# A change to a kernel

A Trainium2 kernel in Tile for eight cores. Each change is traced through the code before it is run; then its result is given, and at the end why.

## The inputs

From the reference program:

~~~python
D_MODEL = 2048
BATCH = 1
SEQ = 256
DEPTH = 2
HEAD_DIM = 128
BRANCH_HEADS = 4
BRANCH_WIDTH = BRANCH_HEADS * HEAD_DIM
N_BRANCH = 4
A_KV_HEADS = 2
A_HALF_WINDOW = 128
B_WIN_ROWS = 8
B_WIN_COLS = 16
C_PATTERNS = ((128, 1), (512, 4), (2048, 16))
C_GROUPS = len(C_PATTERNS)
C_KV_HEADS = BRANCH_HEADS
D_KV_HEADS = 2
GRID_W = 64
ROPE_THETA = 10000.0
Q_BLOCK = 128
NORM_EPS = 1e-6
F32 = jnp.float32
IN_SPLITS = (
    BRANCH_WIDTH, A_KV_HEADS * HEAD_DIM, A_KV_HEADS * HEAD_DIM, BRANCH_WIDTH,
    BRANCH_WIDTH, BRANCH_WIDTH, BRANCH_WIDTH, BRANCH_WIDTH,
    C_GROUPS * BRANCH_WIDTH, C_KV_HEADS * HEAD_DIM, C_KV_HEADS * HEAD_DIM, BRANCH_WIDTH,
    BRANCH_WIDTH, D_KV_HEADS * HEAD_DIM, D_KV_HEADS * HEAD_DIM, BRANCH_WIDTH,
    N_BRANCH * D_MODEL,
)
IN_WIDTH = sum(IN_SPLITS)
IN_OFFSETS = tuple(int(o) for o in np.cumsum(IN_SPLITS)[:-1])
kernel_name = 'hybrid_gated_four_mixer_encoder'
_drawn_inputs = setup_float32
def setup_float32(seed: int = 0) -> dict:
    key = jax.random.key(0)
    ks = jax.random.split(key, 11)
    nrm = jax.random.normal
    return {
        'x': nrm(ks[0], (BATCH, SEQ, D_MODEL), F32),
        'norm_g': 1.0 + 0.02 * nrm(ks[1], (DEPTH, D_MODEL), F32),
        'w_in': nrm(ks[2], (DEPTH, D_MODEL, IN_WIDTH), F32) * D_MODEL ** -0.5,
        'gate_b': 0.1 * nrm(ks[3], (DEPTH, N_BRANCH, D_MODEL), F32),
        'a_sink': 0.5 * nrm(ks[4], (DEPTH, BRANCH_HEADS), F32),
        'b_rpb': 0.1 * nrm(ks[5], (DEPTH, BRANCH_HEADS, 2 * B_WIN_ROWS - 1, 2 * B_WIN_COLS - 1), F32),
        'd_q_norm': 1.0 + 0.02 * nrm(ks[6], (DEPTH, HEAD_DIM), F32),
        'd_k_norm': 1.0 + 0.02 * nrm(ks[7], (DEPTH, HEAD_DIM), F32),
        'w_branch': nrm(ks[8], (DEPTH, N_BRANCH, BRANCH_WIDTH, D_MODEL), F32) * BRANCH_WIDTH ** -0.5,
        'w_out': nrm(ks[9], (DEPTH, D_MODEL, D_MODEL), F32) * D_MODEL ** -0.5,
        'final_norm_g': 1.0 + 0.02 * nrm(ks[10], (D_MODEL,), F32),
    }
def setup_float32(seed=0):
    import zlib
    import numpy as np
    out = dict(_drawn_inputs(seed))
    spreads = {}
    factors = {'norm_g': 8.0,
     'gate_b': 8.0,
     'a_sink': 8.0,
     'b_rpb': 6.749,
     'd_q_norm': 8.0,
     'd_k_norm': 8.0,
     'final_norm_g': 2.865}
    for name, (base, spread) in spreads.items():
        noise = np.random.default_rng([zlib.crc32(name.encode()), seed]).standard_normal(out[name].shape)
        drawn = base * np.exp(spread * noise) if base else spread * noise
        out[name] = __import__('jax').numpy.asarray(drawn.astype(out[name].dtype))
    for name, factor in factors.items():
        out[name] = (out[name] * factor).astype(out[name].dtype)
    return out
def setup_inputs():
    return {k: jnp.asarray(v).astype(jnp.bfloat16) for k, v in setup_float32(0).items()}
~~~

## The kernel

This version passes the check below. Parts that the changes do not touch are left out, as marked.

~~~python
import ml_dtypes
import numpy as np
import concourse.bass as bass
import concourse.tile as tile
from concourse import mybir
BF = mybir.dt.bfloat16
F16 = mybir.dt.float16
F32 = mybir.dt.float32
AF = mybir.ActivationFunctionType
ALU = mybir.AluOpType
AX = mybir.AxisListType
GROUP = [list(range(8))]
# ... lines 13 to 23 left out
def _tables():
# ... lines 25 to 50 left out
    cs = np.clip(t % 64 - 8, 0, 64 - 16)
    col = t % 64
# ... lines 53 to 79 left out
def kernel(tc, ins, outs):
    nc = tc.nc
    x, w_in = ins["x"], ins["w_in"]
    V, S, P, T, Q = nc.vector, nc.scalar, nc.gpsimd, nc.tensor, nc.sync
# ... lines 84 to 93 left out
    dd = Q.snap((pid // 6) * 6656)
    own = Q.snap(pid * 256)
    ctb = Q.snap(t128 + 3584)
    def pick(c_off, t2_off):
        return Q.snap(c_off * not2 + t2_off * is2)
    import contextlib
    with contextlib.ExitStack() as st:
        cst = st.enter_context(tc.sbuf_pool(name="cst", bufs=1))
        wpl = st.enter_context(tc.sbuf_pool(name="wpl", bufs=1))
        wk = st.enter_context(tc.sbuf_pool(name="wk", bufs=2))
        psp = st.enter_context(tc.psum_pool(name="psp", bufs=4))
        psa = st.enter_context(tc.psum_pool(name="psa", bufs=4))
        def pj(shape=(128, 256), dt=F32, name="pj"):
            t = psp.tile([128, 512], dt, name=name, tag="pj")
            return t[:, 0:256] if len(shape) == 2 else t[:].rearrange("p (a f) -> p a f", a=2)
        def pa(shape=(128, 512), dt=F32, name="pa"):
            return psa.tile(list(shape), dt, name=name, tag="pa")
        idb = cst.tile([128, 128], BF, name="idb")
        S.dma_start(out=idb[:], in_=eye_d[:, :])
        vg = cst.tile([16, 128], BF, name="vg")
        Q.dma_start(out=vg[:], in_=ins["norm_g"][0].rearrange("(k p) -> k p", p=128))
        ones = cst.tile([128, 128], F32, name="ones")
# ... lines 116 to 129 stand in the diff
        def pace(d):
            for other in ([loads[-2]] if len(loads) >= 2 else []) + ([gate_on[0]] if gate_on[0] is not None else []):
                tc.add_manual_dep(d.ins, other.ins.name,
                                  mybir.DependencyInfo(mybir.DependencyClass.Sync, mybir.DependencyReason.DATA),
                                  reason="pace")
            loads.append(d)
        def fetch(w, c, src, h, paced):
            d = Q.dma_start(out=w[:, h, :, c], in_=src.rearrange("(r e p) c -> e p r c", e=2, p=128)[h])
            if paced:
                pace(d)
        def load_unit(l, key, off, paced=True):
            w = wpl.tile([128, 2, 8, 128], BF, name=f"w{key}{l}", tag="wu", bufs=6)
            for e in range(2):
                fetch(w, slice(0, 128), w_in[l, :, bass.ds(off, 128)], e, paced)
            W[l, key] = w
        def load_pair(l, key, off, paced=True):
            w = wpl.tile([128, 2, 8, 256], BF, name=f"w{key}{l}", tag="wp", bufs=6)
            for e in range(2):
                fetch(w, slice(0, 256), w_in[l, :, bass.ds(off, 256)], e, paced)
            W[l, key] = w
        def load_two(l, key, off0, off1, paced=True):
            w = wpl.tile([128, 2, 8, 256], BF, name=f"w{key}{l}", tag="wp", bufs=6)
            for i, o in enumerate((off0, off1)):
                for e in range(2):
                    fetch(w, slice(i * 128, (i + 1) * 128), w_in[l, :, bass.ds(o, 128)], e, paced)
            W[l, key] = w
        offs = {}
        offs["q0"] = pick(ctb, dd + p128 * 2)
        offs["k0"] = pick(ctb + 1536, dd + p128 + 512)
        offs["q1"] = pick(ctb + 512, dd + p128 * 2 + 128)
        offs["q2"] = pick(ctb + 1024, t128 + 1536)
        offs["k1"] = pick(t128 + 3072, t128 + 2048)
        offs["v0"] = pick(ctb + 2048, dd + p128 + 768)
        offs["v1"] = pick(Q.snap(((pid % 4) // 2) * 6656) + p128 * 2 + 1152, t128 + 2560)
        offs["z"] = pick(ctb + 2560, dd + p128 * 2 + 1024)
        for n in range(4):
            offs["g", n] = Q.snap(own + (8192 + n * 2048))
        def load_w_rest(l):
            wb = wpl.tile([128, 16, 256], BF, name=f"wb{l}", tag="wp", bufs=6)
            wbv = ins["w_branch"][l].rearrange("n (m p) d -> p (n m) d", p=128)
            for e in range(2):
                pace(Q.dma_start(out=wb[:, e * 8:e * 8 + 8], in_=wbv[:, e * 8:e * 8 + 8]))
            W[l, "wb"] = wb
            wo = wpl.tile([128, 2, 8, 256], BF, name=f"wo{l}", tag="wp", bufs=6)
# ... lines 174 to 180 stand in the diff
        S.dma_start(out=vr[20:22, :], in_=ins["d_k_norm"][:, :])
        Q.dma_start(out=vr[16:18, :], in_=ins["norm_g"][1, bass.ds(own, 256)].rearrange("(k p) -> k p", p=128))
        load_unit(0, "k1", offs["k1"], False)
# ... lines 184 to 213 stand in the diff
        ones16 = cst.tile([128, 128], F16, name="ones16")
        V.memset(ones16[:], 256.0)
        idf = tab[:, 1280:1408]
        perm = [tab[:, 0:128], tab[:, 128:256]]
        idh = cst.tile([128, 128], F16, name="idh")
        V.tensor_copy(out=idh[:], in_=idf)
        idr = cst.tile([128, 128], BF, name="idr")
        V.tensor_copy(out=idr[:], in_=tab[:, 1416:1544])
        perm16 = cst.tile([128, 2, 128], F16, name="perm16")
        V.tensor_copy(out=perm16[:], in_=tab[:, 0:256].rearrange("p (a q) -> p a q", a=2))
        id5 = cst.tile([128, 128], F32, name="id5")
        P.tensor_scalar(id5[:], idf, 1.0 / 32, None, ALU.mult)
        col = lambda c: tab[:, 1408 + c:1409 + c]
        gbh = cst.tile([128, 16], F32, name="gbh")
        P.tensor_scalar(gbh[:], vc[:, 16:32], -1.0, None, ALU.mult)
        g1s = cst.tile([128, 2], F32, name="g1s")
        P.tensor_scalar(g1s[:], vc[:, 32:34], 1.0 / 16, None, ALU.mult)
        for key in ("q2",):
            load_unit(0, key, offs[key], False)
        load_two(0, "v", offs["v0"], offs["v1"], False)
        msk = cst.tile([128, 3, 2, 256], BF, name="msk")
        Q.dma_start(out=msk[:], in_=mask_d[bass.ds(pid, 1)].rearrange("o p s b k -> (o p) s b k"))
        rpb = ins["b_rpb"]
        bias = []
        for l in range(2):
            br = cst.tile([128, 2, 4, 64], BF, name=f"br{l}")
            for r in range(4):
                src = bass.AP(rpb.tensor if hasattr(rpb, "tensor") else rpb,
                              Q.snap((pid % 4) * 465 + (l * 1860 + (7 - r) * 31 + 15 - 63)),
                              [[1, 64], [31, 4], [1, 64]])
                Q.dma_start(out=br[(r % 2) * 64:(r % 2) * 64 + 64, r // 2], in_=src)
            bias.append(br)
        skr = cst.tile([128, 2, 2], BF, name="skr")
        Q.dma_start(out=skr[:], in_=bass.AP(ins["a_sink"].tensor if hasattr(ins["a_sink"], "tensor") else ins["a_sink"],
                                            Q.snap((pid % 2) * 2), [[0, 128], [4, 2], [1, 2]]))
        xo = cst.tile([128, 2, 256], BF, name="xo")
        Q.dma_start(out=xo[:], in_=xv[:, :, bass.ds(own, 256)])
        gfb = cst.tile([128, 256], BF, name="gfb")
        Q.dma_start(out=gfb[:], in_=ins["final_norm_g"][:].rearrange("(o d) -> o d", o=1).broadcast_to([128, 256]))
        load_unit(0, "z", offs["z"])
# ... lines 254 to 261 stand in the diff
        for l in range(2):
            sk = cst.tile([128, 3, 2], F32, name=f"sk{l}")
            V.memset(sk[:], NEG)
            for s in range(2):
                for b in range(2):
                    V.tensor_scalar(sk[:, s, b:b + 1], skr[:, l, s:s + 1], col(5), col(6), ALU.mult, ALU.add)
            nsk = cst.tile([128, 3, 2], F32, name=f"nsk{l}")
            V.tensor_scalar(nsk[:], sk[:], -1.0, None, ALU.mult)
            sink.append((sk, nsk))
            mb = cst.tile([128, 2, 256], BF, name=f"mb{l}")
            P.tensor_scalar(mb[:], bias[l][:].rearrange("p b j k -> p b (j k)"), col(7), None, ALU.mult)
            P.tensor_tensor(out=mb[:], in0=mb[:], in1=msk[:, 2], op=ALU.add)
            m2.append(mb)
            gq = cst.tile([128, 2], F32, name=f"gq{l}")
            for a, r in enumerate((34 + l, 36 + l)):
                V.tensor_scalar(gq[:, a:a + 1], vc[:, r:r + 1], col(3), col(4), ALU.mult, ALU.add)
            gp_ps = pa([128, 2], name="gp")
            T.matmul(gp_ps[:], lhsT=perm[0], rhs=gq[:], start=True, stop=True)
            gp = cst.tile([128, 2], F32, name=f"gpp{l}")
            V.tensor_copy(out=gp[:], in_=gp_ps[:])
            gqs.append((gq, gp))
# ... lines 283 to 289 left out
            tabs = cst.tile([128, 4, 256], F32, name=f"rt{l}", tag="rt")
# ... lines 291 to 295 left out
        xoT = cst.tile([128, 2, 256], BF, name="xoT")
        xog = cst.tile([128, 2, 256], F32, name="xog", tag="jx")
        def residual():
            xo_ps = pa([128, 2, 256], BF, name="xops")
            for eb in range(2):
                for b in range(2):
                    T.transpose(xo_ps[:, eb, b * 128:(b + 1) * 128], xo[:, b, eb * 128:(eb + 1) * 128], idb[:])
            V.tensor_copy(out=xoT[:], in_=xo_ps[:])
            for eb in range(2):
                P.tensor_scalar(xog[:, eb], xoT[:, eb], g1s[:, eb:eb + 1], None, ALU.mult)
        def make_rstd(ss, scale, l):
            ms = wk.tile([128, 2], F32, name=f"ms{l}", tag="ms_", bufs=1)
            V.tensor_scalar(ms[:], ss, 1.0 / (2048 * scale), EPS / scale, ALU.mult, ALU.add)
            dg = wk.tile([128, 2, 128], F32, name=f"dg{l}", tag="dg_", bufs=1)
            for b in range(2):
                V.tensor_scalar(dg[:, b], idf, ms[:, b:b + 1], None, ALU.mult)
            rp = pa([128, 256], name="rp")
            T.matmul(rp[:], lhsT=ones[:], rhs=dg[:].rearrange("p b q -> p (b q)"), start=True, stop=True)
            R = wk.tile([128, 256], F32, name=f"R{l}", tag="R_", bufs=1)
            S.activation(R[:], rp[:], AF.Ln)
            S.activation(R[:], R[:], AF.Exp, scale=-0.5)
            Ri = wk.tile([128, 256], F32, name=f"Ri{l}", tag="R2_", bufs=1)
            V.tensor_scalar(Ri[:], rp[:], col(1), None, ALU.mult)
            rc = wk.tile([128, 2], F32, name=f"rc{l}", tag="rc_", bufs=1)
            S.activation(rc[:], ms[:], AF.Ln)
            S.activation(rc[:], rc[:], AF.Exp, scale=-0.5)
            return rc, R, Ri
        def gather(cc, i, ev, send, pat):
            inc = cc.remote_dma_broadcast_einops(ev, send, remote_sem=cc.sems[i], repeat=pat)
            return lambda: cc.wait_inc(cc.sems[i], inc, acquire=[ev])
        def layer(l, hT, hL, hB, rstd, xres, cc, ev1, ev2, evx):
            lo = hL is not None
            QD = F32 if l == 0 else F16
            UD = F32 if l == 0 else F16
            SD = F16 if l == 0 else BF
            one_ = ones16 if l == 0 else onesb
            order = [*range(0, 16, 2), *range(1, 16, 2)] if l == 0 else list(range(16))
            sk, nsk = sink[l]
            def part(ps, w, h, src, c0=0, lo=False):
                for k in order[8 * h:8 * h + 8]:
                    T.matmul(ps, lhsT=w[:, k % 2, k // 2, c0:c0 + 128], rhs=src(k), start=(k == order[0] and src is hT),
                             stop=(k == order[-1] and (src is hL or not lo)))
            def unit(ps, w, c0, lo=False):
                for h in range(2):
                    for src in ((hT, hL) if lo else (hT,)):
                        part(ps, w, h, src, c0, lo)
            def new():
                return pj([128, 256], name="u")
            def rope_a(ps, key, kind):
                U = wk.tile([128, 256], UD, name=f"U{key}", tag="U", bufs=3)
# ... lines 346 to 352 stand in the diff
                U, sq = us
                _, R, Ri = rstd()
                pp = pa([128, 512], name="pp")
                sel = 0 if kind < 2 else 1
                if kind < 2:
                    T.matmul(pp[:, 256:512], lhsT=one_[:], rhs=sq[:], start=True, stop=True)
                T.matmul(pp[:, 0:256], lhsT=perm[sel] if l == 0 else perm16[:, sel], rhs=U[:], start=True, stop=True)
                if kind < 2:
                    ct, sn = tq[l][:, 2 * kind], tq[l][:, 2 * kind + 1]
                    rf = wk.tile([128, 256], F32, name=f"rf{key}", tag="rf", bufs=2)
                    V.scalar_tensor_tensor(rf[:], pp[:, 256:512], col(0), Ri[:], ALU.mult, ALU.add)
                    S.activation(rf[:], rf[:], AF.Ln)
                    S.activation(rf[:], rf[:], AF.Exp, scale=-0.5)
# ... lines 366 to 368 left out
                t1 = wk.tile([128, 256], F32, name=f"t1{key}", tag="t1", bufs=2)
                t2 = wk.tile([128, 256], F32, name=f"t2{key}", tag="t2", bufs=2)
                P.tensor_tensor(out=t1[:], in0=U[:], in1=ct, op=ALU.mult)
                V.tensor_tensor(out=t2[:], in0=pp[:, 0:256], in1=sn, op=ALU.mult)
                V.tensor_tensor(out=t1[:], in0=t1[:], in1=t2[:], op=ALU.add)
                o = wk.tile([128, 256], QD, name=f"r{key}{l}", tag=f"r{key}", bufs=1)
                if other is None:
                    V.scalar_tensor_tensor(o[:], t1[:], scale, rf[:], ALU.mult, ALU.mult)
                else:
                    V.tensor_tensor(out=t1[:], in0=t1[:], in1=rf[:], op=ALU.mult)
                    V.scalar_tensor_tensor(o[:], t1[:], col(7), other[:], ALU.mult, ALU.add)
# ... lines 380 to 382 left out
            Pm = wk.tile([128, 3, 2, 256], F16, name=f"P{l}", tag="P", bufs=1)
            def scores(j, q, k):
                sp = pa([128, 2, 256], name="sp")
                mk = msk[:, j] if j < 2 else m2[l][:]
                for b in range(2):
                    T.matmul(sp[:, b], lhsT=(idb if j < 2 else idr)[:], rhs=mk[:, b], start=True, stop=False)
                    T.matmul(sp[:, b], lhsT=q[:, b * 128:(b + 1) * 128], rhs=k[:], start=False, stop=True)
                V.tensor_reduce(nm[:, j], sp[:], AX.X, ALU.max, negate=True)
                V.tensor_tensor(out=nm[:, j], in0=nm[:, j], in1=nsk[:, j], op=ALU.min)
                for b in range(2):
                    S.activation(Pm[:, j, b], sp[:, b], AF.Exp, bias=nm[:, j, b:b + 1], accum_out=ls[:, j, b:b + 1])
            zr = wk.tile([128, 3, 256], F32, name=f"zr{l}", tag="zr", bufs=1)
# ... lines 395 to 401 stand in the diff
            fv = wk.tile([128, 2, 128], F16, name=f"fv{l}", tag="fv", bufs=1)
            def vproj(b):
                rc = rstd()[0]
                ps = new()
                for k in order:
                    T.matmul(ps[:], lhsT=hB(k, b), rhs=W[l, "v"][:, k % 2, k // 2], start=(k == order[0]), stop=(k == order[-1]))
                S.activation(vv[:, b], ps[:].rearrange("p (s d) -> p s d", s=2), AF.Copy, scale=rc[:, b:b + 1])
# ... lines 409 to 421 stand in the diff
                gr = wk.tile([128, 2, 256], F32, name="gr", tag="gr", bufs=2)[:, :, 0:w_]
                V.tensor_tensor(out=gr, in0=ps[:, :, 0:w_], in1=rstd()[1][:, o_:o_ + w_].rearrange("p (o f) -> p o f", o=1).broadcast_to([128, 2, w_]), op=ALU.mult)
                for db in range(2):
                    c = l * 8 + n * 2 + db
                    S.activation(gr[:, db], gr[:, db], AF.Exp, scale=-1.0, bias=gbh[:, c:c + 1])
                return gr
            def gate_2(n, gr, b=None):
                V.tensor_scalar(gr, gr, 2.0 ** 60, None, ALU.min)
                S.activation(gr, gr, AF.Ln, bias=1.0)
                w_ = 256 if b is None else 128
# ... lines 432 to 449 stand in the diff
                            for k in order:
# ... lines 451 to 459 stand in the diff
                V.tensor_tensor(out=zr[:, 2], in0=pk1[:], in1=R[:], op=ALU.mult)
                ck = wk.tile([128, 256], F32, name="ck", tag="ck", bufs=1)
                S.activation(ck[:], rk0[:], AF.Copy, scale=col(2))
                pq2 = new()
                unit(pq2[:], W[l, "q2"], 0, lo)
                uq2 = rope_a(pq2, "q2", 2)
# ... lines 466 to 482 stand in the diff
                V.tensor_tensor(out=c1[:], in0=nm[:, 0], in1=nm[:, 1], op=ALU.min)
                V.tensor_tensor(out=c1[:], in0=c1[:], in1=nm[:, 2], op=ALU.min)
                e1 = wk.tile([128, 3, 2], F32, name=f"e1{l}", bufs=1)
                es = wk.tile([128, 3, 2], F32, name=f"es{l}", bufs=1)
                V.tensor_tensor(out=nM[:], in0=c1[:].rearrange("p (o b) -> p o b", o=1).broadcast_to([128, 3, 2]), in1=nm[:], op=ALU.subtract)
                S.activation(e1[:], nM[:], AF.Exp, scale=col(2))
# ... lines 489 to 496 left out
                V.tensor_tensor(out=LL[:], in0=ts[:].rearrange("p (o b) -> p o b", o=1).broadcast_to([128, 3, 2]), in1=tt[:], op=ALU.subtract)
                V.scalar_tensor_tensor(LL[:], LL[:], col(2), tt[:], ALU.mult, ALU.add)
                V.tensor_tensor(out=LL[:], in0=LL[:], in1=es[:], op=ALU.add)
                V.reciprocal(out=LL[:], in_=LL[:])
# ... lines 501 to 507 stand in the diff
                g1 = gate_mm(1, dbs=(0,))
                szT = pa([128, 256], name="szT")
                for b in range(2):
                    T.matmul(szT[:, b * 128:(b + 1) * 128], lhsT=szt[:, b], rhs=idh[:], start=True, stop=True)
                szc = wk.tile([128, 256], F32, name=f"szc{l}", tag="szc", bufs=1)
                S.activation(szc[:], szT[:], AF.Copy, scale=col(2))
                pts = []
                for j in range(3):
# ... lines 516 to 518 left out
                    pt = pa([128, 2, 256], name="pt")
                    for kb in range(2):
                        for b in range(2):
                            T.matmul(pt[:, kb, b * 128:(b + 1) * 128], lhsT=Pm[:, j, b, kb * 128:(kb + 1) * 128], rhs=D[:, b], start=True, stop=True)
# ... lines 523 to 525 left out
                    else:
                        S.activation(s_[:], pt[:], AF.Copy)
                    pts.append(s_)
                gate_mm(1, ps=g1, dbs=(1,))
                send1 = wk.tile([128, 3, 256], F16, name=f"send1{l}", tag="send1", bufs=1)
                for j in range(3):
                    yp = pa([128, 256], name="yp")
                    terms = [(vv[:, :, 0], 0), (fv, 1), (fv, 2)] if j == 0 else [(vv[:, :, j - 1], j)]
                    mms = [(t_, pi, kb) for (t_, pi) in terms for kb in range(2)]
                    for i_, (t_, pi, kb) in enumerate(mms):
                        T.matmul(yp[:], lhsT=t_[:, kb], rhs=pts[pi][:, kb], start=(i_ == 0), stop=(i_ == len(mms) - 1))
                    if j == 0:
                        V.scalar_tensor_tensor(send1[:, 0], yp[:], 1.0 / 32, sz0[:], ALU.mult, ALU.mult)
                    else:
                        V.scalar_tensor_tensor(send1[:, j], yp[:], nc32[:], (szc if j == 1 else szx)[:], ALU.mult, ALU.add)
                gate_2(0, gate_1(0, g0))
                gather(cc, 0, ev1[:], send1[:], "R p a f -> S p R a f")()
            yzb = wk.tile([128, 4, 2, 256], F16, name=f"yzb{l}", tag="yzb", bufs=1)
            wb = W[l, "wb"]
            send2 = [wk.tile([128, 2, 128], F16, name=f"send2{b}{l}", tag=f"send2{b}", bufs=1) for b in range(2)]
            def yz(n, m, b):
                bs = slice(b * 128, (b + 1) * 128)
                if n == 2:
                    return ev1[:, m, 0, bs]
                if n == 1:
                    return yzb[:, m, 1, bs]
                r_ = (0 if n == 0 else 2) + m // 2
                return yzb[:, r_, 0, bs] if m % 2 else ev1[:, 4 + r_, 0, bs]
# ... lines 554 to 560 stand in the diff
                    out[n] = ps
                return out
            def branch_mul(b, n, ps):
                gate = tg[3, b][:] if n == 3 else tg[n, None][:, :, b * 128:(b + 1) * 128]
# ... lines 565 to 571 left out
            def branch(b, g3):
                gr3 = gate_1(3, g3, b)
                ps = branch_mm(b)
                a = branch_mul(b, 2, ps[2])
                c = branch_mul(b, 0, ps[0])
                gate_2(3, gr3, b)
                a = add(a, c)
                a = add(a, branch_mul(b, 1, ps[1]))
                add(a, branch_mul(b, 3, ps[3]), send2[b])
            with tc.manual_schedule(engines={mybir.EngineType.PE, mybir.EngineType.DVE}):
                gr1 = gate_1(1, g1)
                gate_2(1, gr1)
# ... lines 584 to 594 stand in the diff
            wo = W[l, "wo"]
            if l == 0:
                x1 = cst.tile([128, 2, 256], F32, name="x1")
                s3 = cst.tile([128, 2, 130], F32, name="s3")
                sp = pa([128, 2], name="ssp")
                for b in range(2):
                    bs = slice(b * 128, (b + 1) * 128)
                    ps = new()
                    for eb in range(2):
# ... lines 604 to 610 stand in the diff
                            d_ = V.scalar_tensor_tensor(s3[:, b, eb * 64:(eb + 1) * 64].bitcast(F16), ps[:, es_], g2s[:, eb:eb + 1], xog[:, eb, bs], ALU.mult, ALU.add)
                        return d_
# ... lines 613 to 619 stand in the diff
                        s3_end = message()
                    for eb in range(2):
                        T.matmul(sp[:, b:b + 1], lhsT=sqx[:, eb], rhs=ones[:, 0:1], start=(eb == 0), stop=(eb == 1))
                V.tensor_copy(out=s3[:, 1, 128:130], in_=sp[:])
                gate_on[0] = s3_end
                load_unit(1, "q2", offs["q2"])
                load_two(1, "v", offs["v0"], offs["v1"])
                wait_b = gather(cc, 4, evx[:, 1], s3[:, 1], "R p f -> S p R f")
                wait_a()
                wait_b()
                return x1
            s4 = [cst.tile([128, 129], F32, name=f"s4{b}") for b in range(2)]
            waits = []
            for b in range(2):
                ps = new()
                for k in range(16):
                    T.matmul(ps[:], lhsT=ev2[b][:, k // 2, k % 2], rhs=wo[:, k % 2, k // 2], start=(k == 0), stop=(k == 15), skip_group_check=True)
                    if k == 0:
# ... lines 638 to 649 stand in the diff
        ev1, ev2 = bufs12(0)
# ... lines 651 to 657 stand in the diff
            load_pair(1, f"g{n}", offs["g", n])
        load_w_rest(1)
        ev3h = ev3[:].bitcast(F16)
        r1 = []
        def rstd1():
            if not r1:
                ss1 = cst.tile([128, 2], F32, name="ss1")
                V.tensor_reduce(ss1[:], ev3[:, 1, :, 128:130].rearrange("p r b -> p b r"), AX.X, ALU.add)
                r1.append(make_rstd(ss1[:], 256.0, 1))
            return r1[0]
        ev1, ev2 = bufs12(1)
        ev4 = [cst.tile([128, 8, 129], F32, name=f"ev4{b}", tag=f"hl{b}") for b in range(2)]
        with tc.collective(replica_groups=GROUP, shared_outs=[ev1[:], ev2[0][:], ev2[1][:], ev4[0][:], ev4[1][:]], sems=5) as cc:
            layer(1, lambda k: ev3h[:, :, k // 2, (k % 2) * 128:(k % 2) * 128 + 128], None,
                  lambda k, b: ev3h[:, b, k // 2, (k % 2) * 128:(k % 2) * 128 + 128], rstd1, x1, cc, ev1, ev2, ev4)
        ob = cst.tile([128, 2, 2048], BF, name="ob", tag="big8")
        epsf = cst.tile([128, 1], F32, name="epsf")
        V.memset(epsf[:], EPS / 256)
        ov = outs[0][0].rearrange("(b p) d -> p b d", p=128)
        for b in range(2):
            ev4h = ev4[b][:].bitcast(F16)
            ss2 = wk.tile([128, 1], F32, name="ss2", tag="ss2", bufs=2)
            rcf = wk.tile([128, 1], F32, name="rcf", tag="rcf", bufs=2)
            V.tensor_reduce(ss2[:], ev4[b][:, :, 128:129].rearrange("p r o -> p o r"), AX.X, ALU.add)
            S.activation(rcf[:], ss2[:], AF.Ln, scale=1.0 / (2048 * 256), bias=epsf[:])
# ... lines 683 to 690 stand in the diff
~~~

## The check

Each version is built for the chip and then run in the instruction-level simulator with its race detector on. The run must end, and the outputs must be finite and agree with the reference within bounds. A version can fail by a data race, a semaphore race, a deadlock, NaN or inf, wrong values, a read of memory that it has not written, or a refusal by the build. The simulator fills memory that was never written with NaN and refuses most reads of bytes that still belong to an earlier tile. Tile gives a tile its slot at its first write; tiles of one tag take their slots in the order in which the code first writes them, while other ready work may be reordered; a deadlock over slots is found when the kernel is built. The race detector takes semaphore waits and drains, with what follows from them, as order. Queue order serves between TensorE's matmuls and transposes, except in the row-tile case below; on another engine it does not order a compute instruction's write after an earlier compute instruction's read, whatever the distance. It also counts as data races, when nothing orders them, two engines on one PSUM bank and 32-partition quadrant, reads included; two matmuls from different row tiles of one tiling mode into one bank and quadrant; and two Pool instructions in which different Q7 cores both read or both write the same 16 partitions, the cores being counted from each operand's start partition. A wait on an engine's compute instruction covers its earlier compute instructions. Most reads of SBUF or PSUM bytes last written under another tensor's name are refused, padding included.

## Change 1, to the kernel above

~~~diff
--- before.py
+++ after.py
@@ -116,14 +116,9 @@
         onesb = cst.tile([128, 128], BF, name="onesb")
         V.memset(onesb[:], 1.0)
         V.memset(ones[:], 1.0)
-        warm = pj(name="warm")
-        for i in range(40):
-            T.matmul(warm[:, 0:128], lhsT=onesb[:], rhs=onesb[:], start=True, stop=True)
         vr = cst.tile([40, 128], BF, name="vr")
         xs = cst.tile([128, 2, 2048], BF, name="xs", tag="big8")
         xv = x[0].rearrange("(b p) d -> p b d", p=128)
-        for c in range(4):
-            Q.dma_start(out=xs[:, :, c * 512:(c + 1) * 512], in_=xv[:, :, c * 512:(c + 1) * 512])
         W = {}
         loads = []
         gate_on = [None]
@@ -174,7 +169,14 @@
             for e in range(2):
                 fetch(wo, slice(0, 256), ins["w_out"][l], e, True)
             W[l, "wo"] = wo
-        for key in ("q0", "k0", "q1"):
+        def load_x(c):
+            Q.dma_start(out=xs[:, :, c * 512:(c + 1) * 512], in_=xv[:, :, c * 512:(c + 1) * 512])
+        W[0, "q0"] = wpl.tile([128, 2, 8, 128], BF, name="wq00", tag="wu", bufs=6)
+        for h in range(2):
+            load_x(2 * h)
+            load_x(2 * h + 1)
+            fetch(W[0, "q0"], slice(0, 128), w_in[0, :, bass.ds(offs["q0"], 128)], h, False)
+        for key in ("k0", "q1"):
             load_unit(0, key, offs[key], False)
         S.dma_start(out=vr[0:16, :], in_=ins["gate_b"][:, :, :].rearrange("l n (b p) -> (l n b) p", p=128))
         S.dma_start(out=vr[18:20, :], in_=ins["d_q_norm"][:, :])
@@ -184,30 +186,35 @@
         tab = cst.tile([128, 1544], F32, name="tab")
         Q.dma_start(out=tab[:], in_=tab_d[bass.ds(pid, 1)].rearrange("o p w -> (o p) w"))
         vc = cst.tile([128, 40], F32, name="vc")
-        gT = pj(dt=BF, name="gT")[:, 0:16]
-        T.transpose(gT, vg[:], idb[0:16, 0:16])
-        g0c = cst.tile([128, 16], F32, name="g0c")
-        V.tensor_copy(out=g0c[:], in_=gT)
         hh = [cst.tile([128, 8, 256], F16, name=f"hh{i}", tag=f"hh{i}") for i in range(2)]
         hl = [cst.tile([128, 8, 256], F16, name=f"hl{i}", tag=f"hl{i}") for i in range(2)]
         ssq = cst.tile([128, 2], F32, name="ssq")
-        xts = []
-        for c in range(4):
-            xt = pa([128, 4, 256], BF, name="xt")
-            for kk in (0, 2, 1, 3):
-                for b in range(2):
-                    T.transpose(xt[:, kk, b * 128:(b + 1) * 128], xs[:, b, (c * 4 + kk) * 128:(c * 4 + kk + 1) * 128], idb[:])
-            xts.append(xt)
-        for k in (*range(0, 16, 2), *range(1, 16, 2)):
-            src = xts[k // 4][:, k % 4]
-            last = S.activation(hh[k // 8][:, k % 8], src, AF.Copy, scale=g0c[:, k:k + 1])
-            V.scalar_tensor_tensor(hl[k // 8][:, k % 8], src, g0c[:, k:k + 1], hh[k // 8][:, k % 8], ALU.mult, ALU.subtract)
-        for b in range(2):
-            jk = wk.tile([128, 2048], BF, name="jk", tag="ev20", bufs=1)
-            sq_ = S.activation(jk[:], xs[:, b], AF.Square, accum_out=ssq[:, b:b + 1])
-            tc.add_manual_dep(sq_.ins, last.ins.name,
-                              mybir.DependencyInfo(mybir.DependencyClass.Sync, mybir.DependencyReason.DATA),
-                              reason="after x^T")
+        XO = [0, 2, 4, 6, 1, 3, 5, 7]
+        def x_transpose(h):
+            out = []
+            for c in (2 * h, 2 * h + 1):
+                xt = pa([128, 4, 256], BF, name="xt")
+                for kk in (0, 2, 1, 3):
+                    for b in range(2):
+                        T.transpose(xt[:, kk, b * 128:(b + 1) * 128], xs[:, b, (c * 4 + kk) * 128:(c * 4 + kk + 1) * 128], idb[:])
+                if h == 0:
+                    warm(6)
+                out.append(xt)
+            return out
+        def x_split(h, xts):
+            for k in XO:
+                src, g = xts[k // 4][:, k % 4], g0c[:, 8 * h + k:8 * h + k + 1]
+                S.activation(hh[h][:, k], src, AF.Copy, scale=g)
+                V.scalar_tensor_tensor(hl[h][:, k], src, g, hh[h][:, k], ALU.mult, ALU.subtract)
+        g0c = cst.tile([128, 16], F32, name="g0c")
+        warm_ps = pj(name="warm")
+        def warm(n):
+            for i in range(n):
+                T.matmul(warm_ps[:, 0:128], lhsT=onesb[:], rhs=onesb[:], start=True, stop=True)
+        jk = wk.tile([128, 2048], BF, name="jk", tag="ev20", bufs=1)
+        def x_squares():
+            for b in range(2):
+                S.activation(jk[:], xs[:, b], AF.Square, accum_out=ssq[:, b:b + 1])
         vT = pa([128, 40], BF, name="vT")
         T.transpose(vT[:, 16:38], vr[0:22, :], idb[0:22, 0:22])
         V.tensor_copy(out=vc[:, 16:38], in_=vT[:, 16:38])
@@ -254,8 +261,6 @@
         for n in range(4):
             load_pair(0, f"g{n}", offs["g", n])
         load_w_rest(0)
-        for key in ("q0", "k0", "q1", "k1"):
-            load_unit(1, key, offs[key])
         sink = []
         m2 = []
         gqs = []
@@ -346,7 +351,7 @@
                 S.activation(U[:], ps[:], AF.Copy)
                 sq = None
                 if kind < 2:
-                    sq = wk.tile([128, 256], SD, name=f"sq{key}", tag="sq", bufs=2)
+                    sq = wk.tile([128, 256], SD, name=f"sq{key}", tag="sq", bufs=3)
                     S.activation(sq[:], ps[:], AF.Square, scale=1.0 / 16 if l == 0 else 1.0)
                 return U, sq
             def rope_b(us, key, kind, scale, other=None):
@@ -395,7 +400,7 @@
             tz = wk.tile([128, 3, 256], F32, name=f"tz{l}", tag="tz", bufs=1)
             def sigm(sl):
                 S.activation(tz[:, sl], zr[:, sl], AF.Exp, scale=-1.0)
-                P.tensor_scalar(tz[:, sl], tz[:, sl], 2.0 ** 60, None, ALU.min)
+                V.tensor_scalar(tz[:, sl], tz[:, sl], 2.0 ** 60, None, ALU.min)
                 S.activation(tz[:, sl], tz[:, sl], AF.Ln, bias=1.0)
                 S.activation(tz[:, sl], tz[:, sl], AF.Exp, scale=-1.0)
             vv = wk.tile([128, 2, 2, 128], F16, name=f"vv{l}", tag="vv", bufs=1)
@@ -409,13 +414,15 @@
                 V.tensor_scalar(zr[:, 1, b * 128:(b + 1) * 128], ps[:, 128:256], rc[:, b:b + 1], None, ALU.mult)
                 P.tensor_scalar(fv[:, b], vv[:, b, 0], col(2), None, ALU.mult)
             tg = {}
+            marks = {}
             def gate_mm(n, b=None, ps=None, dbs=(0, 1)):
                 ps = pj([128, 2, 256], name="g") if ps is None else ps
                 for db in dbs:
                     for k in order:
                         lw = W[l, f"g{n}"][:, k % 2, k // 2, db * 128:(db + 1) * 128]
                         out = ps[:, db] if b is None else ps[:, db, 0:128]
-                        T.matmul(out, lhsT=lw, rhs=hT(k) if b is None else hB(k, b), start=(k == order[0]), stop=(k == order[-1]))
+                        d_ = T.matmul(out, lhsT=lw, rhs=hT(k) if b is None else hB(k, b), start=(k == order[0]), stop=(k == order[-1]))
+                        marks.setdefault((n, b, db), d_)
                 return ps
             def gate_1(n, ps, b=None):
                 w_, o_ = (256, 0) if b is None else (128, b * 128)
@@ -432,18 +439,35 @@
                 t_ = wk.tile([128, 2, w_], F32, name=f"tg{n}{b}", tag=f"tg{n}{b or 0}", bufs=1)
                 S.activation(t_[:], gr, AF.Exp, scale=-1.0)
                 tg[n, b] = t_
-            PE_ = {mybir.EngineType.PE}
-            with tc.manual_schedule(engines=PE_):
-                pq0, pk0, pq1, pk1 = new(), new(), new(), new()
+            ENG = {mybir.EngineType.PE, mybir.EngineType.DVE, mybir.EngineType.Activation}
+            with tc.manual_schedule(engines=ENG):
+                pq0, pk0, pq1 = new(), new(), new()
                 if l == 0:
-                    for ps, key, h, src in ((pq0, "q0", 0, hT), (pq0, "q0", 0, hL), (pq0, "q0", 1, hT), (pk0, "k0", 0, hT), (pk0, "k0", 0, hL),
-                                            (pq0, "q0", 1, hL), (pk0, "k0", 1, hT), (pk0, "k0", 1, hL)):
-                        part(ps[:], W[l, key], h, src, 0, True)
+                    warm(24)
+                    gT = warm_ps[:, 128:136].bitcast(BF)
+                    T.transpose(gT, vg[:], idb[0:16, 0:16])
+                    V.tensor_copy(out=g0c[:], in_=gT)
+                    x_split(0, x_transpose(0))
+                    def group(ps, key, g):
+                        for src in (hT, hL):
+                            for k in GR[g]:
+                                T.matmul(ps[:], lhsT=W[l, key][:, k % 2, k // 2], rhs=src(k), start=(k == 0 and src is hT), stop=(k == 15 and src is hL))
+                    GR = [[0, 2, 4, 6], [8, 10, 12, 14], [1, 3, 5, 7], [9, 11, 13, 15]]
+                    group(pq0, "q0", 0)
+                    x_split(1, x_transpose(1))
+                    for g in range(1, 4):
+                        group(pq0, "q0", g)
+                    x_squares()
                     uq0 = rope_a(pq0, "q0", 0)
+                    for g in range(4):
+                        group(pk0, "k0", g)
                     uk0 = rope_a(pk0, "k0", 1)
                     unit(pq1[:], W[l, "q1"], 0, lo)
+                    uq1 = rope_a(pq1, "q1", 0)
+                    pk1 = new()
                     unit(pk1[:], W[l, "k1"], 0, lo)
                 else:
+                    pk1 = new()
                     four = [(pq0, "q0"), (pk0, "k0"), (pq1, "q1"), (pk1, "k1")]
                     for b in range(2):
                         for ps, key in four:
@@ -451,9 +475,9 @@
                                 T.matmul(ps[:, b * 128:(b + 1) * 128], lhsT=W[l, key][:, k % 2, k // 2], rhs=hB(k, b), start=(k == 0), stop=(k == 15))
                     uq0 = rope_a(pq0, "q0", 0)
                     uk0 = rope_a(pk0, "k0", 1)
+                    uq1 = rope_a(pq1, "q1", 0)
                 rq0 = rope_b(uq0, "q0", 0, SCALE)
                 rk0 = rope_b(uk0, "k0", 1, 1.0)
-                uq1 = rope_a(pq1, "q1", 0)
                 rq1 = rope_b(uq1, "q1", 0, SCALE)
                 uk1 = rope_a(pk1, "k1", 2)
                 R = rstd()[1]
@@ -466,17 +490,18 @@
                 vproj(0)
                 scores(0, rq0, rk0)
                 rk1 = rope_b(uk1, "k1", 2, 1.0, ck)
+                vproj(1)
                 scores(1, rq1, rk0)
+                sigm(slice(1, 3))
                 rq2 = rope_b(uq2, "q2", 2, SCALE)
-                vproj(1)
                 pz = new()
                 unit(pz[:], W[l, "z"], 0)
-                scores(2, rq2, rk1)
-                sigm(slice(1, 3))
                 szt = wk.tile([128, 2, 128], F16, name=f"szt{l}", tag="szt", bufs=1)
                 P.tensor_tensor(out=szt[:].rearrange("p b d -> p (b d)"), in0=zr[:, 1], in1=tz[:, 1], op=ALU.mult)
                 szx = wk.tile([128, 256], F32, name=f"szx{l}", tag="szx", bufs=1)
-                V.scalar_tensor_tensor(szx[:], zr[:, 2], col(2), tz[:, 2], ALU.mult, ALU.mult)
+                P.tensor_tensor(out=szx[:], in0=zr[:, 2], in1=tz[:, 2], op=ALU.mult)
+                P.tensor_scalar(szx[:], szx[:], col(2), None, ALU.mult)
+                scores(2, rq2, rk1)
                 g0 = gate_mm(0)
                 nM = wk.tile([128, 3, 2], F32, name=f"nM{l}", bufs=1)
                 c1 = wk.tile([128, 2], F32, name=f"c1{l}", bufs=1)
@@ -501,7 +526,7 @@
                 V.tensor_tensor(out=LL[:], in0=LL[:], in1=e1[:], op=ALU.mult)
                 V.tensor_tensor(out=zr[:, 0], in0=pz[:], in1=R[:], op=ALU.mult)
                 sigm(slice(0, 1))
-                sz0 = wk.tile([128, 256], F32, name=f"sz0{l}", tag="sq", bufs=2)
+                sz0 = wk.tile([128, 256], F32, name=f"sz0{l}", tag="ck", bufs=1)
                 P.tensor_tensor(out=sz0[:], in0=zr[:, 0], in1=tz[:, 0], op=ALU.mult)
                 if l == 0:
                     residual()
@@ -554,7 +579,7 @@
             def branch_mm(b):
                 out = {}
                 for n in (2, 0, 1, 3):
-                    ps = pj([128, 2, 256], name="br")[:, :, 0:128]
+                    ps = (pa([128, 2, 256], name="br") if n in (2, 0) else pj([128, 2, 256], name="br"))[:, :, 0:128]
                     for db in range(2):
                         for m in range(4):
                             T.matmul(ps[:, db], lhsT=wb[:, n * 4 + m, db * 128:(db + 1) * 128], rhs=yz(n, m, b), start=(m == 0), stop=(m == 3))
@@ -584,11 +609,21 @@
                 g2 = gate_mm(2)
                 g3 = gate_mm(3, 0)
                 gr2 = gate_1(2, g2)
-                V.tensor_tensor(out=yzb[:], in0=ev1[:, 4:8, 1:3], in1=ev1[:, 0:4, 1:3], op=ALU.mult)
                 gate_2(2, gr2)
+                if l == 0:
+                    gate_on[0] = marks[2, None, 1]
+                    for key in ("q0", "k0"):
+                        load_unit(1, key, offs[key])
+                for b, e in ((0, V), (1, P)):
+                    bs = slice(b * 128, (b + 1) * 128)
+                    e.tensor_tensor(out=yzb[:, :, :, bs], in0=ev1[:, 4:8, 1:3, bs], in1=ev1[:, 0:4, 1:3, bs], op=ALU.mult)
                 branch(0, g3)
                 wait_a = gather(cc, 1, ev2[0][:], send2[0][:], "R p a f -> S p R a f")
-                branch(1, gate_mm(3, 1))
+                g3 = gate_mm(3, 1)
+                if l == 0:
+                    gate_on[0] = marks[3, 1, 1]
+                    load_unit(1, "q1", offs["q1"])
+                branch(1, g3)
                 wait_b = gather(cc, 2, ev2[1][:], send2[1][:], "R p a f -> S p R a f")
                 wait_a()
                 wait_b()
@@ -604,7 +639,10 @@
                         es_ = slice(eb * 128, (eb + 1) * 128)
                         for r in range(8):
                             for db in range(2):
-                                T.matmul(ps[:, es_], lhsT=wo[:, db, r, es_], rhs=ev2[b][:, r, db], start=(r == 0 and db == 0), stop=(r == 7 and db == 1))
+                                d_ = T.matmul(ps[:, es_], lhsT=wo[:, db, r, es_], rhs=ev2[b][:, r, db], start=(r == 0 and db == 0), stop=(r == 7 and db == 1))
+                    if b == 1:
+                        gate_on[0] = d_
+                        load_unit(1, "k1", offs["k1"])
                     def message():
                         for eb in range(2):
                             es_ = slice(eb * 128, (eb + 1) * 128)
@@ -613,7 +651,7 @@
                     if b == 0:
                         message()
                         wait_a = gather(cc, 3, evx[:, 0, :, 0:128], s3[:, 0, 0:128], "R p f -> S p R f")
-                    sqx = wk.tile([128, 2, 128], F32, name=f"sqx{b}", tag="sq", bufs=2)
+                    sqx = wk.tile([128, 2, 128], F32, name=f"sqx{b}", tag="t1", bufs=2)
                     V.scalar_tensor_tensor(x1[:, :, bs], ps[:].rearrange("p (a q) -> p a q", a=2), 32.0, xres[:, :, bs], ALU.mult, ALU.add)
                     S.activation(sqx[:], x1[:, :, bs], AF.Square)
                     if b == 1:
@@ -638,12 +676,18 @@
                         for eb in range(2):
                             T.matmul(ps[:, eb * 128:(eb + 1) * 128], lhsT=xres[:, eb, b * 128:(b + 1) * 128], rhs=id5[:], start=False, stop=False, skip_group_check=True)
                 jq = wk.tile([128, 256], F32, name="jq", tag="gm", bufs=3)
-                S.activation(jq[:], ps[:], AF.Square, scale=32.0, accum_out=s4[b][:, 128:129])
+                s4s = wk.tile([128, 1], F32, name="s4s", tag="s4s", bufs=2)
+                S.activation(jq[:], ps[:], AF.Square, scale=32.0, accum_out=s4s[:])
                 V.scalar_tensor_tensor(s4[b][:].bitcast(F16)[:, 0:256], ps[:], 2.0, gfb[:], ALU.mult, ALU.mult)
+                V.tensor_copy(out=s4[b][:, 128:129], in_=s4s[:])
                 waits.append(gather(cc, 3 + b, evx[b][:], s4[b][:], "R p f -> S p R f"))
             for w_ in waits:
                 w_()
-        r0 = make_rstd(ssq[:], 1.0, 0)
+        r0 = []
+        def rstd0():
+            if not r0:
+                r0.append(make_rstd(ssq[:], 1.0, 0))
+            return r0[0]
         def bufs12(l):
             return (wk.tile([128, 8, 3, 256], F16, name=f"ev1{l}", tag="ev1", bufs=1),
                     [wk.tile([128, 8, 2, 128], F16, name=f"ev2{b}{l}", tag=f"ev2{b}", bufs=1) for b in range(2)])
@@ -651,7 +695,7 @@
         ev3 = cst.tile([128, 2, 8, 130], F32, name="ev3", tag="big8")
         with tc.collective(replica_groups=GROUP, shared_outs=[ev1[:], ev2[0][:], ev2[1][:], ev3[:]], sems=5) as cc:
             x1 = layer(0, lambda k: hh[k // 8][:, k % 8], lambda k: hl[k // 8][:, k % 8],
-                       lambda k, b: hh[k // 8][:, k % 8, b * 128:(b + 1) * 128], lambda: r0, xoT, cc, ev1, ev2, ev3)
+                       lambda k, b: hh[k // 8][:, k % 8, b * 128:(b + 1) * 128], rstd0, xoT, cc, ev1, ev2, ev3)
         tq[1] = rope_tables(1)
         load_unit(1, "z", offs["z"])
         for n in range(4):
@@ -683,8 +727,6 @@
             S.activation(rcf[:], rcf[:], AF.Exp, scale=-0.5)
             for h in range(2):
                 c = h * 1024
-                V.tensor_scalar(ob[:, b, c:c + 512].rearrange("p (r f) -> p r f", f=256), ev4h[:, 4 * h:4 * h + 2, 0:256], rcf[:], None, ALU.mult)
-                V.tensor_scalar(ob[:, b, c + 512:c + 640], ev4h[:, 4 * h + 2, 0:128], rcf[:], None, ALU.mult)
-                S.activation(ob[:, b, c + 640:c + 768], ev4h[:, 4 * h + 2, 128:256], AF.Copy, scale=rcf[:])
+                V.tensor_scalar(ob[:, b, c:c + 768].rearrange("p (r f) -> p r f", f=256), ev4h[:, 4 * h:4 * h + 3, 0:256], rcf[:], None, ALU.mult)
                 S.activation(ob[:, b, c + 768:c + 1024], ev4h[:, 4 * h + 3, 0:256], AF.Copy, scale=rcf[:])
                 Q.dma_start(out=ov[:, b, c:c + 1024], in_=ob[:, b, c:c + 1024])
~~~

### Trace

1. The hunks in the diff's order.
   - Warm-up: the old `warm` block and the four `xs` DMAs go. `load_x` now interleaves them with the `q0` fetches (tag `wu`).
   - Head: `g0c`, the transposes and the split of x become `x_transpose`, `x_split`, `warm` and `x_squares`. One `jk` (tag `ev20`) replaces two.
   - Loads: layer 1's `q0`, `k0`, `q1`, `k1` move into layer 0's body behind `gate_on`.
   - `sq` gets bufs=3, and `sigm` clamps on Vector. `gate_mm` records `marks`.
   - Schedule block: PE, DVE and Activation are all manual. Layer 0 runs `group`; `uq1` and `pk1` move.
   - `vproj(1)`, `sigm(1:3)` and `scores(2)` move, and `szx` goes to Pool.
   - `sz0` takes tag `ck`. Branch tiles 2 and 0 take `pa`.
   - `yzb` is split over Vector and Pool. `sqx` takes tag `t1`. `s4s` is new.
   - `rstd0` is lazy. The final scaling uses one Vector op per 768 columns.

2. x loading. For h=0, columns 0:512 and 512:1024 arrive, then the even half of `q0`; for h=1, 1024:2048, then the odd half. `fetch` writes `w[:, h, :, c]` with row index 2r+e, so `w[:, k % 2, k // 2]` is chunk k. Both halves of `wq00` are written before their reads.

3. Does `group` cover each chunk once with proper flags? GR is evens 0..6, evens 8..14, odds 1..7, odds 9..15. The first matmul has k=0 with `hT`, so start. The last has k=15 with `hL`, so stop. That is 16 chunks times two sources, or 32 matmuls. Group 0 needs only `hh[0]`/`hl[0]`, and `x_split(0, ...)` fills those first. Each `pj` tile is a whole bank, so no other start clears its bits.

4. Indices of `x_split`. For h=1, k=7: `xts[1][:, 3]` is chunk c=3, kk=3, which is 15; `g0c` column 8+7=15. For h=0, k=0: chunk 0, column 0. The numbers agree.

5. `gT = warm_ps[:, 128:136].bitcast(BF)` is 8 words, hence 16 bf16. The transpose of `vg` [16,128] gives [128,16]. The Trainium skill's PSUM page says 2-byte transposes write pairs into whole words; 16 contiguous elements on a 4-byte start are aligned. Vector then reads that bank while `warm(6)` writes columns 0:128 of it. Could they collide? They belong to one tile, and Tile serializes two engines on one bank of a tensor. The same rule covers Activation and Vector both reading `xt`.

6. `pj` slots, 4: warm, pq0, pk0, pq1; `pk1` comes fifth. The last accesses of warm are in `x_transpose(0)`, earlier in the manual order, so slot 1 frees. `pq2` is sixth and needs pq0, last read by `rope_a`, also earlier. Later g2, g3, br1, br3 make four; g1 has been read by `gate_1(1, g1)` before. Closed.

7. `pa` slots, 4: xt0, xt1, xt2, xt3, then `rp` from `make_rstd`. `x_split(0)` and `x_split(1)` precede it. `rp` is read by Activation and Vector in the same call, before `pp`. For the branches, 2 and 0 take two `pa` slots, with readers on Vector after the matmuls.

8. Work tags with three engines fixed in order. `U` (3): q0, k0, q1, and fourth k1; its write needs U q0 released, and `rope_b(uq0)` stands before. `sq` (3): q0, k0, q1 are all written before the first `rope_b`, which is exactly three. With two buffers `uq1` would stall in Activation's order. `ck`: read by `rope_b(uk1, ..., ck)`, before `sz0` is written. `t1` for `sqx`: the rope uses are finished. No cycle among these.

9. Moved loads. The `wu` order is q0, k0, q1, k1, q2, z for layer 0, six slots, then q0, k0, q1, k1, q2, z of layer 1. Layer 1's q0 reuses a slot whose reads end early. `marks[2, None, 1]` is set by `gate_mm(2)` and `marks[3, 1, 1]` by `gate_mm(3, 1)`, both before use. `message` has its own local `d_`.

10. `jk` and `xs` against the collective. `jk` is tag `ev20`, bufs=1, and so is `ev2[0]`; `xs` and `ev3` share `big8`. Both `ev2[0]` and `ev3` stand in `shared_outs`, and `jk` is now first written inside the `with`. Can a peer overwrite `xs` or `jk`? A peer's gather 1 follows its wait on gather 0 from all cores. This core's send 0 depends on the scores, hence on `rstd0` and `ssq`, hence on the squares. So the data order holds. For slots, if entry into `tc.collective` already claimed `ev2[0]`, `jk` would wait for a tile that lives to the end of the layer, and the build would find a deadlock. If the slot is taken at the first gather that writes it, `jk` comes first. The code of that entry is not printed; the first explicit write of `ev2[0]` in the printed lines is the gather, after `x_squares`. For `xs`, already in its slot, only a release is awaited. The question stays open as the main risk.

11. `yzb`: Vector writes columns 0:128 of every row, Pool 128:256, with SBUF operands throughout. `yz` reads both afterwards under Tile's waits. `szx` on Pool is zr·tz and then times `col(2)`, the old product. `sigm(1:3)` now follows both `vproj` calls and the write to `zr[:, 2]`, so its input is complete.

12. `s4s` is written by Activation's accumulator and copied to `s4[:, 128:129]` before the gather. The 768-column Vector op reads three rows of 256 and writes 768; the remaining 256 stay on Activation. `sq` shrinks from two fp32 buffers to three fp16 ones, so space falls.

13. Weighing: the arithmetic, flags, tags and moved reads close. The riskiest new access is the write of `jk` inside the collective's scope. What closes it is that the first printed write of `ev2[0]` is gather 1, behind `ssq`. A slot deadlock at the build is the alternative; a pass is the likelier forecast.

Verdict before the run: it passes the check (chance of passing: 63 in 100).

### Result

The version deadlocked.

~~~text
concourse.bass_interp.DeadlockException: Deadlock detected!
Tile ev3_267 (needed by I-269, InstRemoteDMABroadcastHostgenTriggerAnt from kernel.py::696) is waiting for a slot of tag 'big8' of pool 'cst' (bufs=1); all of that tag's slots are held by xs_121.
Tile rt1_1255 (needed by I-1256, InstTensorScalarPtr from kernel.py::297) is waiting for a slot of tag 'rt' of pool 'cst' (bufs=1); all of that tag's slots are held by rt0_257.
Tile wo0_214 (needed by I-215, InstDMACopy from kernel.py::132) is waiting for a slot of tag 'wp' of pool 'wpl' (bufs=6); all of that tag's slots are held by wb0_211, wg00_199, wg10_202, wg20_205, wg30_208, wv0_173.
If the tiles on a line above must be live at the same time, raise bufs= for their tag or give some of them another tag.
Core 0, ins I-421, InstActivation from kernel.py::217 deadlocked waiting for instruction I-269, InstRemoteDMABroadcastHostgenTriggerAnt from kernel.py::696 to start in instruction I-421
Core 0, ins I-422, InstActivation from kernel.py::217 deadlocked waiting for instruction I-421, InstActivation from kernel.py::217 to complete in instruction I-422
Core 0, ins I-422, InstActivation from kernel.py::217 deadlocked waiting for instruction I-269, InstRemoteDMABroadcastHostgenTriggerAnt from kernel.py::696 to start in instruction I-422
Core 0, ins I-424, InstActivation from kernel.py::351 deadlocked waiting for instruction I-422, InstActivation from kernel.py::217 to start in instruction I-424
Core 0, ins I-426, InstActivation from kernel.py::355 deadlocked waiting for instruction I-424, InstActivation from kernel.py::351 to start in instruction I-426
Core 0, ins I-460, InstActivation from kernel.py::351 deadlocked waiting for instruction I-426, InstActivation from kernel.py::355 to start in instruction I-460
Core 0, ins I-460, InstActivation from kernel.py::351 deadlocked waiting for instruction I-424, InstActivation from kernel.py::351 to start in instruction I-460
[cut]
~~~

## Trying a fix

Step 10 named it: entry into the collective (I-269) precedes jk's first write on tag ev20. I-421, the first square, waits for I-269, whose ev3 waits in big8 for xs, which the squares read. jk needs a tag outside shared_outs; yzb's slot is free then.

~~~diff
--- before.py
+++ after.py
@@ -212,5 +212,5 @@
             for i in range(n):
                 T.matmul(warm_ps[:, 0:128], lhsT=onesb[:], rhs=onesb[:], start=True, stop=True)
-        jk = wk.tile([128, 2048], BF, name="jk", tag="ev20", bufs=1)
+        jk = wk.tile([128, 2048], BF, name="jk", tag="yzb", bufs=1)
         def x_squares():
             for b in range(2):
~~~

With jk on tag yzb, the squares need nothing from I-269; they end, xs frees big8 and the entry runs. Both jk and yzb take 4096 bytes per partition, so no space is added, and yzb is first written after the squares and in full. Step 10's data order protects xs. The waits of wo0 and rt1 should clear later. The remaining risk is a second fault in the moved loads or the three-engine schedule, hidden so far. Chance of passing: 77 in 100.

The patched version passed the check.

The run confirms that the shared tag was what closed the cycle: one changed tag ends the deadlock, although the readers of `xs` still stand behind the entry. The patch cures the fault and gives up no line of the change but the old tag; `yzb` now waits for the squares, which its data already follow. The moved loads and the other hunks passed together, none tested alone, and the patched version was not run on a chip.

## Why change 1 failed

The check's rule decides: tiles of one tag are first written in the order of the code. The message shows that entering the collective claims `ev3`, a member of `shared_outs`; the same holds for `ev2[0]`, as the passing run bears out. Before the change, the transposes and the squares stood ahead of the `with`, so `jk` took its slot first and `xs` was released without waiting for the entry.

On a chip. The build stops while the instructions are being ordered, so no program exists and nothing reaches a chip.

The trace in hindsight. Step 10 went wrong in its choice between two readings. It stated that a claim at entry would deadlock the build, then leaned on "the first explicit write of `ev2[0]` in the printed lines is the gather" and left the question open. The printed argument `shared_outs=[...]` hands the destinations over at entry, which counts as their first write.

Its remark that for `xs` "only a release is awaited" holds, and the patched version passes with those readers behind the entry. What it missed is that this release comes from the squares, so it hangs on the slot of `jk`.

Step 13 then named the right access, treated gather 1 as closing it and forecast a pass. Step 7 also left out `vT` and `gp`, `pa` tiles first written ahead of the `xt` tiles; no fault in the result is traced to that.

To carry over. When work moves inside a `tc.collective` scope, treat entry as the point where every SBUF `shared_outs` tile not yet written claims its slot. A tile first written later in code order that needs the slot of a shared tile waits until that tile is released, so neither the entry nor that release may depend on it. `ob` on `big8` is such a tile and is safe, because it comes after the last use of `ev3`. A late reader of an older tile whose slot a shared tile needs is safe only if it waits for nothing that the entry must provide.
